# A change to a kernel

A Trainium2 kernel in raw Bass. Each change is traced through the code before it is run; then its result is given, and at the end why.

## The inputs

From the reference program:

~~~python
D_MODEL = 1024
BATCH = 1
SEQ = 512
DEPTH = 2
DEC_BATCH = 8
DEC_SEQ = 4
PAST_LEN = 2048
PAGE_SIZE = 128
N_MIXERS = 2
N_LRU_LAYERS = (DEPTH + 1) // 2
N_SWA_LAYERS = DEPTH // 2
D_RNN = D_MODEL
LRU_BLOCKS = 8
LRU_BLOCK = D_RNN // LRU_BLOCKS
CONV_W = 4
LRU_C = 8.0
N_HEADS = 16
HEAD_DIM = 64
N_KV_HEADS = 2
GROUP = N_HEADS // N_KV_HEADS
WINDOW = 128
BLK = WINDOW
QKV_DIM = (N_HEADS + 2 * N_KV_HEADS) * HEAD_DIM
D_FF = 4 * D_MODEL
ALPHA = (2.0 * DEPTH) ** 0.25
BETA = (8.0 * DEPTH) ** -0.25
LN_EPS = 1e-5
kernel_name = 'hybrid_rglru_swa_sink_decoder_step'
~~~

The reference program's inputs, by name, type and shape:

~~~text
x_prompt: float32 [1, 512, 1024]
x_sample: float32 [8, 4, 1024]
state_lru_h: float32 [1, 8, 1024]
state_lru_conv: float32 [1, 8, 3, 1024]
cache_swa_k: float32 [1, 8, 128, 2, 64]
cache_swa_v: float32 [1, 8, 128, 2, 64]
lru_w_x: float32 [1, 1024, 1024]
lru_b_x: float32 [1, 1024]
lru_w_y: float32 [1, 1024, 1024]
lru_b_y: float32 [1, 1024]
lru_conv_w: float32 [1, 4, 1024]
lru_conv_b: float32 [1, 1024]
lru_w_ga: float32 [1, 8, 128, 128]
lru_b_ga: float32 [1, 8, 128]
lru_w_gi: float32 [1, 8, 128, 128]
lru_b_gi: float32 [1, 8, 128]
lru_lam: float32 [1, 1024]
lru_w_out: float32 [1, 1024, 1024]
lru_b_out: float32 [1, 1024]
swa_w_qkv: float32 [1, 1024, 1280]
swa_b_qkv: float32 [1, 1280]
swa_sinks: float32 [1, 16]
swa_w_o: float32 [1, 1024, 1024]
swa_b_o: float32 [1, 1024]
mlp_w_up: float32 [2, 1024, 4096]
mlp_w_down: float32 [2, 4096, 1024]
ln1_g: float32 [2, 1024]
ln1_b: float32 [2, 1024]
ln2_g: float32 [2, 1024]
ln2_b: float32 [2, 1024]
~~~

## The kernel

This version passes the check below. Parts that the changes do not touch are left out, as marked.

~~~python
import numpy as np
import concourse.bass as bass
from concourse import mybir
from contextlib import ExitStack
F32 = mybir.dt.float32
F32R = mybir.dt.float32r
ALU = mybir.AluOpType
ACT = mybir.ActivationFunctionType
AX = mybir.AxisListType
D = 1024
SEQ, DEC_B, DEC_T = 512, 8, 4
NS = DEC_B * DEC_T
TOK = SEQ + NS
KT = D // 128
DFF = 4 * D
CHUNKS = DFF // 512
WIN = 128
NB = SEQ // WIN
NKV, GRP, HD = 2, 8, 64
CONV = 4
ALPHA = float(4.0 ** 0.25)
EPS = 1e-5
GELU_IN = 1.0 / 0.044715
GELU_OUT = 0.044715 * float(np.sqrt(2.0 / np.pi))
NEG = -1.0e30
HALF = [(0, 256), (256, TOK - 256)]
HW = TOK - 256
VEC = {}
# ... lines 29 to 33 left out
    VEC[_name] = (_at, _cols)
    _at += _cols
NVEC = _at
def step_width(T):
    return WIN + NS if T == 16 else (WIN if T < 4 else 2 * WIN)
def tile_pos(L, h, m):
    return 16 * L + 8 * h + m
BESIDE = [(2,), (3, 4), (5, 6), (7,)]
STAGES = 4
SLOTS = 8
BANKS = 8
def build(nc, xp_t, xs_t, vec, w_y, w_x, w_ga, w_gi, w_out, w_qkv, w_o, w_up, w_down,
          ck_t, cache_k, cache_v, y_t, small, k_p, v_p, k_s, v_s):
    ctx = ExitStack()
    with ctx:
        top = [nc.sbuf_base]
        def place(name, shape, dt, at=None):
            size = int(np.prod(shape[1:])) * 4
            if at is None:
                at = (top[0] + 31) // 32 * 32
                top[0] = at + size
            t = nc.alloc_sbuf_tensor_at(name, shape, dt, offset=at)
            t_at[name] = at
            return t
# ... lines 58 to 66 left out
        vecs = place("vecs", [128, NVEC], F32)
# ... lines 68 to 73 left out
        dv = place("dv", [128, 12, KT], F32)
        tiny = place("tiny", [128, 8, KT], F32)
# ... lines 76 to 112 left out
        def q_tile(i):
            return (q_a if i < 4 else q_b)[:, i % 4, :]
        bank = ctx.enter_context(nc.psum_tensor("bank", [128, BANKS, 512], F32))
        def sem(name):
            return ctx.enter_context(nc.semaphore(name))
        s_vec = sem("vec_loaded")
# ... lines 119 to 126 left out
        s_sp, s_spe = sem("softplus_in"), sem("softplus_exp")
        s_dv = sem("derived_ready")
        s_gsq, s_gin, s_gth, s_gy = sem("gelu_sq"), sem("gelu_in"), sem("gelu_tanh"), sem("gelu_y")
        s_halo, s_conv0, s_conv = sem("halo_ready"), sem("conv_first"), sem("conv_done")
# ... lines 131 to 151 left out
        def V(name, a=0, n=1):
            at = VEC[name][0]
            return vecs[:, at + a:at + a + n]
        reader = []
        mark = {}
        def plan(name, who):
            mark[name] = len(reader)
            reader.extend(who)
# ... lines 160 to 165 left out
        def plan_tiles(name, L):
            plan((name, L, 0, 0), "V" * 2)
            plan((name, L, 0, 2), "V" * 6)
            plan((name, L, 1, 0), "V" * 2)
            plan(("ln", L, 0), "AV")
            plan((name, L, 1, 2), "V" * 6)
        def plan_mlp(l):
            plan(("ln", 2 * l, 1), "AV")
            plan(("up", l), "A" * 8)
            plan(("loop", l), ("V" * 16 + "A" * 8) * (CHUNKS - 1))
            plan_tiles("down", 2 * l + 1)
        def unit_of(name, L, h, m):
            return mark[(name, L, h, 0 if m < 2 else 2)] + (m if m < 2 else m - 2)
# ... lines 179 to 188 left out
        def read_by(n, who):
            return sum(1 for r in reader[:n] if r == who)
# ... lines 191 to 193 left out
        def quad(view, g, j):
            return view[:, 2 * j:2 * j + 2, 512 * g:512 * g + 512]
# ... lines 196 to 198 left out
        def plan_jobs(name, kinds):
            job_at[name] = (len(jobs), ring[0])
            for k in kinds:
                jobs.append((k, ring[0]))
                ring[0] += k == "w"
# ... lines 204 to 215 left out
        def frees(name, end, n=4):
            w = job_at[name][1]
            for k in range(n):
                free_at[w + k] = end
# ... lines 220 to 229 left out
        for g, n in enumerate((4, 4, 2)):
            frees(("qkv", g), mark[("qkv", g, 1)] + n, n)
        def next_jobs(s):
            p, h = s // 2, s % 2
            j = (job_at[("pair", p + 1)] if p < 3 else job_at[("o", 0, 0)])[0]
            return range(j, j + 2) if h == 0 else range(j + 2, j + (5 if p < 3 else 4))
        def next_slabs(name):
            return range(job_at[name][0], job_at[name][0] + 4)
        def score_bank(T):
            return (mark["attention"] + 2 * (T % 2)) % BANKS
        def trans_bank(kb):
            return (mark["attention"] + 4 + kb) % BANKS
        def pv_bank(T):
            return (mark["attention"] + 6 + T % 2) % BANKS
        def mixed(T, dst):
            src = bank[:, pv_bank(T), 0:256]
            if T < 16:
                n, i = T // 4, 2 * (T % 4)
                return (dst[:, i:i + 2, WIN * n:WIN * n + WIN],
                        src.rearrange("p (i q) -> p i q", i=2))
            return (dst[:, :, SEQ:TOK].rearrange("p i (b t) -> p b i t", t=DEC_T),
                    src.rearrange("p (b i t) -> p b i t", b=DEC_B, i=KT))
        @block.sync
        def _(sp):
            def load(j, src, i=None, per=0):
                if i is None:
                    if j >= STAGES:
                        sp.wait_ge(s_wlo, j - STAGES + 1)
                else:
                    sp.wait_ge(s_wlo, i * per + (j - STAGES + 1))
                n = int(np.prod(src.shape[1:]))
                dst = stage[:, j % STAGES, 0:n]
                if len(src.shape) == 3:
                    dst = dst.rearrange("p (k c) -> p k c", k=src.shape[1])
                sp.dma_start(dst, src).then_inc(s_arrived[j % STAGES], 16)
            def load_pair(name, view, c, jj=0):
                for k in range(2):
                    load(job_at[name][0] + jj + k, view[:, 4 * k:4 * k + 4, c:c + 256])
            def load_quad(name, view, g):
                for k in range(4):
                    load(job_at[name][0] + k, quad(view, g, k))
            def load_mlp(l):
                j0 = job_at[("mlp", l)][0]
                for k in range(4):
                    load(j0 + k, quad(uv[l], 0, k))
                with sp.Fori(0, CHUNKS - 1) as i:
                    for k in range(4):
                        load(j0 + 4 + k, dwv[l][:, bass.ds(i * 4 + k, 1), :], i, 8)
                    for k in range(4):
                        load(j0 + 8 + k, uv[l][:, 2 * k:2 * k + 2, bass.ds(i * 512 + 512, 512)], i, 8)
                for k in range(4):
                    load(j0 + 8 * (CHUNKS - 1) + 4 + k, dwv[l][:, 4 * (CHUNKS - 1) + k, :])
            def load_x(k):
                sp.dma_start(acc[:, 2 * k:2 * k + 2, 0:256],
                             xp_t[256 * k:256 * k + 256, 0:256].rearrange("(k p) t -> p k t", p=128))\
                    .then_inc(s_xa[k], 16)
# ... lines 286 to 326 left out
        def split_targets(j):
            kind, w = jobs[j]
            if kind == "g":
                p = (j - 4) // 5
                return gate_hi[:, p % 2, :], gate_lo[:, p % 2, :], stage[:, j % STAGES, 0:512]
            return w_hi[:, w % SLOTS, :], w_lo[:, w % SLOTS, :], stage[:, j % STAGES, :]
        @block.scalar
        def _(act):
            A = nc.scalar.activation
            seq = [0]
            def ordered(ins):
                seq[0] += 1
                ins.then_inc(s_seqA, 1)
                return seq[0]
            def split(js, i=None, per=0, per_units=0, freed=0):
                for j in js:
                    hi, _, raw = split_targets(j)
                    kind, w = jobs[j]
                    if i is None:
                        act.wait_ge(s_arrived[j % STAGES], arrivals[j])
                        if kind == "w" and w >= SLOTS:
                            act.wait_ge(s_unit, free_at[w - SLOTS])
                        if kind == "g" and j >= 14:
                            act.wait_ge(s_unit, mark[("gate", 2 * ((j - 4) // 5) - 3)] + 4)
                    else:
                        act.wait_ge(s_arrived[j % STAGES], i * (16 * per // STAGES) + arrivals[j])
                        act.wait_ge(s_unit, i * per_units + freed)
                    A(hi, raw, ACT.Copy).then_inc(s_whi, 1)
            def unit(n):
                act.wait_ge(s_unit, n + 1)
                return bank[:, n % BANKS, :]
            def x_split(h, ks=range(4)):
                c0, n = HALF[h]
                for k in ks:
                    if h == 0:
                        act.wait_ge(s_xa[k], 16)
                    elif k == 0:
                        act.wait_ge(s_xb, 32)
                    A(x_hi[:, 2 * k:2 * k + 2, c0:c0 + n], acc[:, 2 * k:2 * k + 2, c0:c0 + n], ACT.Copy)\
                        .then_inc(s_xhi, 1)
            act.dma_start(vecs[:, :], vec).then_inc(s_vec, 16)
            x_split(0, [0])
            split([0])
            x_split(0, [1, 2])
            split([1])
            x_split(0, [3])
            split([2, 3])
            act.wait_ge(s_sp, 1)
            A(tiny[:, 2, :], tiny[:, 1, :], ACT.Exp, scale=-1.0).then_inc(s_spe, 1)
            act.wait_ge(s_dv, 1)
            def chain(s):
                p, (_, n) = s // 2, HALF[s % 2]
                m0 = mark[("gate", s)]
                if s >= 1:
                    act.wait_ge(s_p, s)
                for t in range(2):
                    m = 2 * p + t
                    A(th_r[:, t, :n], unit(m0 + 2 * t)[:, :n], ACT.Tanh, bias=dv[:, 0, m:m + 1], scale=0.5)\
                        .then_inc(s_evA, 1)
                    A(th_g[:, t, :n], unit(m0 + 2 * t + 1)[:, :n], ACT.Tanh, bias=dv[:, 1, m:m + 1], scale=0.5)\
                        .then_inc(s_evA, 1)
                act.wait_ge(s_evA, read_by(m0 + 4, "A"))
                for t in range(2):
                    m = 2 * p + t
                    last = ordered(A(decay[:, t, :n], th_r[:, t, :n], ACT.Exp, bias=dv[:, 2, m:m + 1],
                                     scale=dv[:, 2, m:m + 1]))
                act.wait_ge(s_seqA, last)
                for t in range(2):
                    m = 2 * p + t
                    last = ordered(A(th_r[:, t, :n], th_r[:, t, :n], ACT.Tanh, bias=dv[:, 3, m:m + 1],
                                     scale=dv[:, 3, m:m + 1]))
                return last
            def chain_root(s, last):
                _, n = HALF[s % 2]
                act.wait_ge(s_seqA, last)
                A(th_r[:, :, :n], th_r[:, :, :n], ACT.Sqrt).then_inc(s_root, 1)
            def chain_hi(s):
                p, (c0, n) = s // 2, HALF[s % 2]
                act.wait_ge(s_p, s + 1)
                A(m_hi[:, 2 * p:2 * p + 2, c0:c0 + n], z[:, s % 2, :, :n], ACT.Copy).then_inc(s_phi, 1)
            def copy_u(s, t):
                p, h = s // 2, s % 2
                n = HALF[h][1]
                src = unit(mark[("x", s)] + t)
                if h == 1:
                    ordered(A(us[:, t, :, 3:], src[:, 256:n].rearrange("p (b t) -> p b t", t=DEC_T),
                              ACT.Identity, bias=V("b_x", 2 * p + t)))
                A(u[:, t, 3:3 + 256], src[:, 0:256], ACT.Identity, bias=V("b_x", 2 * p + t)).then_inc(s_evA, 1)
            def gelu_in(s, t):
                p, (_, n) = s // 2, HALF[s % 2]
                A(z[:, s % 2, t, :n], unit(mark[("y", s)] + t)[:, :n], ACT.Identity,
                  bias=V("b_y", 2 * p + t)).then_inc(s_evA, 1)
                if t:
                    act.wait_ge(s_evA, read_by(mark[("y", s)] + 2, "A"))
                    if s >= 1:
                        act.wait_ge(s_gy, s)
                    A(sq[:, :, :n], z[:, s % 2, :, :n], ACT.Square).then_inc(s_gsq, 1)
            def gelu_tanh(s):
                _, n = HALF[s % 2]
                act.wait_ge(s_gin, s + 1)
                A(sq[:, :, :n], sq[:, :, :n], ACT.Tanh, scale=GELU_OUT).then_inc(s_gth, 1)
            for s in range(8):
                _, n = HALF[s % 2]
                act.wait_ge(s_halo, s + 1)
                copy_u(s, 0)
                if s:
                    split(next_jobs(s)[:1])
                copy_u(s, 1)
                if s == 0:
                    x_split(1)
                    split([4])
                    act.wait_ge(s_dv, 1)
                    split(next_jobs(s)[:1])
                if s >= 1:
                    gelu_tanh(s - 1)
                if s >= 2:
                    chain_hi(s - 2)
                if s >= 1:
                    last = chain(s - 1)
                act.wait_ge(s_conv, s + 1)
                if s >= 1:
                    act.wait_ge(s_unit, mark[("gate", s - 1)] + 4)
                A(xc_hi[:, :, :n], xc[s % 2][:, :, :n], ACT.Copy).then_inc(s_xchi, 1)
                if s >= 2:
                    act.wait_ge(s_plo, s - 1)
                gelu_in(s, 0)
                if s >= 1:
                    chain_root(s - 1, last)
                gelu_in(s, 1)
                split(next_jobs(s)[1:])
            chain_hi(6)
            split(range(job_at[("o", 0, 1)][0], job_at[("o", 0, 1)][0] + 4))
# ... lines 459 to 461 left out
            def square(L, h, m):
                c0, n = HALF[h]
                pos = tile_pos(L, h, m)
                act.wait_ge(s_s1, pos + 1)
                if pos >= 2:
                    act.wait_ge(s_s2, pos - 1)
                A(sqt[:, pos % 2, :n], acc[:, m, c0:c0 + n], ACT.Square).then_inc(s_sqt, 1)
            def norm_stats(L, h):
                _, n = HALF[h]
                m0 = mark[("ln", L, h)]
                idx = 2 * L + h
                if idx:
                    act.wait_ge(s_xhat, 4 * idx)
                A(mean[:, :n], unit(m0)[:, :n], ACT.Copy).then_inc(s_evA, 1)
                act.wait_ge(s_var, idx + 1)
                A(rstd[:, :n], msq[:, :n], ACT.Sqrt).then_inc(s_std, 1)
            def norm_apply(L, h, beside=lambda t: None):
                c0, n = HALF[h]
                idx = 2 * L + h
                for k in range(KT):
                    act.wait_ge(s_xhat, 4 * idx + k // 2 + 1)
                    g, b = V("ln_g", L * KT + k), V("ln_b", L * KT + k)
                    xhat = acc[:, k, c0:c0 + n]
                    if L < 3:
                        A(x_hi[:, k, c0:c0 + n], xhat, ACT.Identity, bias=b, scale=g).then_inc(s_yhi, 1)
                        if 8 * idx + k >= 2:
                            act.wait_ge(s_ylo, 8 * idx + k - 1)
                        A(y_tmp[:, k % 2, :n], xhat, ACT.Identity, bias=b, scale=g).then_inc(s_y, 1)
                    elif k % 2 == 0:
                        A(xhat, xhat, ACT.Identity, bias=b, scale=g).then_inc(s_yout[0], 1)
                    if k % 2:
                        beside(k // 2)
            def tiles(L, early, late):
                def beside(t):
                    for m in BESIDE[t]:
                        square(L, 1, m)
                    split(late[t:t + 1])
                for m in range(KT):
                    split(early[m:m + 1])
                    square(L, 0, m)
                square(L, 1, 0)
                square(L, 1, 1)
                norm_stats(L, 0)
                norm_apply(L, 0, beside)
            def up(l, q, c=0, i=0):
                c0, n = HALF[q // 4]
                n0 = mark[("up", l)] + 24 * c + q
                t0 = (CHUNKS * l + c) * 8 + q
                act.wait_ge(s_unit, i * 24 + (n0 + 1))
                act.wait_ge(s_hsq, i * 8 + (t0 + 1))
                A(relu[:, q % 2, :n], bank[:, n0 % BANKS, :n], ACT.Relu).then_inc(s_evA, 1)
                act.wait_ge(s_evA, i * 8 + read_by(n0 + 1, "A"))
                A(m_hi[:, q % 4, c0:c0 + n], relu[:, q % 2, :n], ACT.Square).then_inc(s_hhi, 1)
# ... lines 515 to 518 left out
                def beside(t):
                    up(l, t)
                    split(range(j0 + 6 + t, min(j0 + 7 + t, j0 + 8)))
# ... lines 522 to 533 left out
            def qkv(g, h, ts=range(4)):
                c0, n = HALF[h]
                for t in ts:
                    i = 4 * g + t
                    src = unit(mark[("qkv", g, h)] + t)[:, :n]
                    if i < 2:
                        A((k_t if i == 0 else v_t)[:, c0:c0 + n], src, ACT.Identity, bias=V("b_qkv", i))\
                            .then_inc(s_evA, 1)
                    else:
                        bq = dv[:, 4, i - 2:i - 1]
                        if h == 1:
                            ordered(A(q_s[:, :, i - 2, :], src[:, 256:n].rearrange("p (b t) -> p b t", t=DEC_T),
                                      ACT.Identity, bias=bq, scale=HD ** -0.5))
                        A(q_tile(i - 2)[:, c0:c0 + 256], src[:, 0:256], ACT.Identity, bias=bq, scale=HD ** -0.5)\
                            .then_inc(s_evA, 1)
            qj = [job_at[("qkv", g)][0] for g in range(3)]
            split(range(qj[1], qj[1] + 2))
            norm_stats(1, 1)
            def beside_qkv(t):
                qkv(0, 0, [t])
                split(range(qj[1] + 2 + t, min(qj[1] + 3 + t, qj[1] + 4)))
# ... lines 555 to 567 left out
            def exponentials(T):
                w = step_width(T)
                act.wait_ge(s_max, T + 1)
                for e in range(4):
                    pr = probs[:, T % 3, e, 0:w]
                    ordered(A(pr, pr, ACT.Exp, bias=stat[:, T % 2, 1, e:e + 1], accum_out=stat[:, T % 2, 2, e:e + 1]))
                A(stat[:, T % 2, 4, :], stat[:, T % 2, 3, :], ACT.Exp).then_inc(s_exp, 1)
            exponentials(0)
            qkv(2, 0, range(2))
# ... lines 577 to 601 left out
        def _(dve):
            vt = nc.vector
            seq = [0]
            def ordered(ins):
                seq[0] += 1
                ins.then_inc(s_seqV, 1)
                dve.wait_ge(s_seqV, seq[0])
            def split(js, i=None, per=0):
                for j in js:
                    hi, lo, raw = split_targets(j)
                    dve.wait_ge(s_whi, j + 1 if i is None else i * per + (j + 1))
                    vt.tensor_tensor(lo, raw, hi.bitcast(F32), ALU.subtract).then_inc(s_wlo, 1)
            def unit(n):
                dve.wait_ge(s_unit, n + 1)
                return bank[:, n % BANKS, :]
            def x_split(h, ks=range(4)):
                c0, n = HALF[h]
                for k in ks:
                    dve.wait_ge(s_xhi, 4 * h + k + 1)
                    vt.tensor_tensor(x_lo[:, 2 * k:2 * k + 2, c0:c0 + n], acc[:, 2 * k:2 * k + 2, c0:c0 + n],
                                     x_hi[:, 2 * k:2 * k + 2, c0:c0 + n].bitcast(F32), ALU.subtract).then_inc(s_xlo, 1)
            vt.memset(ones[:, :], 1.0 / D).then_inc(s_const, 1)
            vt.memset(zeros[:, :], 0.0).then_inc(s_const, 1)
            vt.memset(tiny[:, 6, :], 0.0).then_inc(s_hsq, 2)
            vt.memset(tiny[:, 7, :], 0.0).then_inc(s_hlo, 2)
            dve.wait_ge(s_vec, 16)
            lam = V("lam", 0, KT)
            ordered(vt.tensor_scalar(tiny[:, 0, :], lam, -1.0, None, ALU.mult))
            vt.tensor_tensor(tiny[:, 1, :], tiny[:, 0, :], lam, ALU.max).then_inc(s_sp, 1)
            vt.tensor_scalar(dv[:, 0, :], V("b_ga", 0, KT), 0.5, None, ALU.mult)
            vt.tensor_scalar(dv[:, 1, :], V("b_gi", 0, KT), 0.5, None, ALU.mult)
            vt.tensor_scalar(dv[:, 4, :], V("b_qkv", 2, KT), HD ** -0.5, None, ALU.mult)
            for L in range(3):
                vt.tensor_scalar(dv[:, 5 + L, :], V("ln_g", L * KT, KT), ALPHA, None, ALU.mult)
                if L == 1:
                    vt.scalar_tensor_tensor(dv[:, 8 + L, :], V("ln_b", L * KT, KT), ALPHA, V("b_o", 0, KT),
                                            ALU.mult, ALU.add)
                else:
                    vt.tensor_scalar(dv[:, 8 + L, :], V("ln_b", L * KT, KT), ALPHA, None, ALU.mult)
            x_split(0, [0])
            split([0])
            x_split(0, [1, 2])
            split([1])
            x_split(0, [3])
            split([2, 3])
            dve.wait_ge(s_spe, 1)
            e, zz, z2, f = (tiny[:, k, :] for k in (2, 3, 4, 5))
            ordered(vt.tensor_scalar(zz, e, 2.0, None, ALU.add))
            ordered(vt.reciprocal(z2, zz))
            ordered(vt.tensor_tensor(zz, e, z2, ALU.mult))
            ordered(vt.tensor_tensor(z2, zz, zz, ALU.mult))
            ordered(vt.tensor_scalar(f, z2, 1.0 / 15.0, None, ALU.mult))
            for k in (13, 11, 9, 7, 5, 3):
                ordered(vt.scalar_tensor_tensor(f, f, 1.0 / k, z2, ALU.add, ALU.mult))
            ordered(vt.scalar_tensor_tensor(f, f, 1.0, zz, ALU.add, ALU.mult))
            ordered(vt.tensor_scalar(f, f, 2.0, None, ALU.mult))
            ordered(vt.tensor_scalar(tiny[:, 0, :], tiny[:, 0, :], 0.0, None, ALU.max))
            ordered(vt.tensor_tensor(f, f, tiny[:, 0, :], ALU.add))
            ordered(vt.tensor_scalar(dv[:, 3, :], f, 2.0, None, ALU.mult))
            vt.tensor_scalar(dv[:, 2, :], f, -4.0, None, ALU.mult).then_inc(s_dv, 1)
            def halo(s):
                p, h = s // 2, s % 2
                if s:
                    dve.wait_ge(s_conv, s)
                if h == 0:
                    vt.memset(u[:, :, 0:3], 0.0).then_inc(s_halo, 1)
                else:
                    at = VEC["conv_state"][0] + 2 * p * DEC_B * 3
                    state = vecs[:, at:at + 2 * DEC_B * 3].rearrange("p (t b k) -> p t b k", t=2, b=DEC_B)
                    for t in range(2):
                        seq[0] += 1
                        vt.tensor_copy(us[:, t, :, 0:3], state[:, t]).then_inc(s_seqV, 1)
                    vt.tensor_copy(u[:, :, 0:3], u[:, :, 256:259]).then_inc(s_halo, 1)
            def gated(s):
                _, n = HALF[s % 2]
                dve.wait_ge(s_evA, read_by(mark[("gate", s)] + 4, "A"))
                vt.scalar_tensor_tensor(th_g[:, :, :n], th_g[:, :, :n], 1.0, xc[s % 2][:, :, :n], ALU.add, ALU.mult)\
                    .then_inc(s_gated, 1)
            def recur(s):
                p, h = s // 2, s % 2
                c0, n = HALF[h]
                dve.wait_ge(s_root, s + 1)
                dve.wait_ge(s_gated, s + 1)
                ordered(vt.scalar_tensor_tensor(th_r[:, :, :n], decay[:, :, :n], 1.0, th_r[:, :, :n],
                                                ALU.add, ALU.mult))
                ordered(vt.scalar_tensor_tensor(th_g[:, :, :n], th_r[:, :, :n], 0.5, th_g[:, :, :n],
                                                ALU.mult, ALU.mult))
                if h == 1:
                    first = slice(256, n, DEC_T)
                    h0 = V("h0", 2 * p * DEC_B, 2 * DEC_B).rearrange("p (t b) -> p t b", t=2)
                    t3 = tiny[:, 6:8, :]
                    ordered(vt.tensor_tensor(t3, decay[:, :, first], h0, ALU.mult))
                    ordered(vt.tensor_tensor(th_g[:, :, first], th_g[:, :, first], t3, ALU.add))
                    ordered(vt.memset(decay[:, :, first], 0.0))
                for t in range(2):
                    m = 2 * p + t
                    init = 0.0 if h == 0 else out_small[:, m, 0:1]
                    ins = vt.tensor_tensor_scan(th_r[:, t, :n], decay[:, t, :n], th_g[:, t, :n], init,
                                                ALU.mult, ALU.add)
                    ins.then_inc(s_scan, 1)
                dve.wait_ge(s_scan, 2 * s + 2)
                for t in range(2):
                    m = 2 * p + t
                    seq[0] += 1
                    vt.tensor_copy(out_small[:, m, 0:1], th_r[:, t, 255:256]).then_inc(s_seqV, 1)
                    if h == 1:
                        seq[0] += 1
                        vt.tensor_copy(out_small[:, m, 1:9], th_r[:, t, 256 + DEC_T - 1:n:DEC_T]).then_inc(s_seqV, 1)
                dve.wait_ge(s_gy, s + 1)
                vt.scalar_tensor_tensor(z[:, s % 2, :, :n], th_r[:, :, :n], 0.5, z[:, s % 2, :, :n],
                                        ALU.mult, ALU.mult).then_inc(s_p, 1)
            def gelu_out(s):
                _, n = HALF[s % 2]
                dve.wait_ge(s_gth, s + 1)
                vt.scalar_tensor_tensor(z[:, s % 2, :, :n], sq[:, :, :n], 1.0, z[:, s % 2, :, :n], ALU.add, ALU.mult)\
                    .then_inc(s_gy, 1)
            halo(0)
            for s in range(8):
                p, h = s // 2, s % 2
                c0, n = HALF[h]
                if s == 0:
                    x_split(1)
                    split([4])
                split(next_jobs(s)[:1])
                if s:
                    gelu_out(s - 1)
                xcs = xc[s % 2]
                dve.wait_ge(s_conv0, s + 1)
                for k in range(1, CONV):
                    for t in range(2):
                        m = 2 * p + t
                        wk = V("conv_w", k * KT + m)
                        ins = vt.scalar_tensor_tensor(xcs[:, t, 0:256], u[:, t, k:k + 256], wk, xcs[:, t, 0:256],
                                                      ALU.mult, ALU.add)
                        if h == 1:
                            seq[0] += 1
                            ins.then_inc(s_seqV, 1)
                            xs = xcs[:, t, 256:n].rearrange("p (b t) -> p b t", t=DEC_T)
                            ins = vt.scalar_tensor_tensor(xs, us[:, t, :, k:k + DEC_T], wk, xs, ALU.mult, ALU.add)
                        if k == CONV - 1 and t == 1:
                            ins.then_inc(s_conv, 1)
                        else:
                            seq[0] += 1
                            ins.then_inc(s_seqV, 1)
                    if k < CONV - 1:
                        dve.wait_ge(s_seqV, seq[0])
                if h == 1:
                    for t in range(2):
                        m = 2 * p + t
                        rows = out_small[:, m, 9:36].rearrange("p (b k) -> p b k", k=3)
                        seq[0] += 2
                        vt.tensor_copy(rows[:, 0, :], u[:, t, 256:259]).then_inc(s_seqV, 1)
                        vt.tensor_copy(rows[:, 1:9, :], us[:, t, :, DEC_T:DEC_T + 3]).then_inc(s_seqV, 1)
                if s < 7:
                    halo(s + 1)
                if s:
                    gated(s - 1)
                    recur(s - 1)
                dve.wait_ge(s_gsq, s + 1)
                vt.scalar_tensor_tensor(sq[:, :, :n], sq[:, :, :n], GELU_IN, z[:, s % 2, :, :n], ALU.add, ALU.mult)\
                    .then_inc(s_gin, 1)
                split(next_jobs(s)[1:])
            split(range(job_at[("o", 0, 1)][0], job_at[("o", 0, 1)][0] + 4))
            gelu_out(7)
            gated(7)
            recur(7)
            def tile_done(L, h, m, src, n_read):
                c0, n = HALF[h]
                if n_read > 8:
                    dve.wait_ge(s_evV, n_read - 8)
                vt.tensor_tensor(acc[:, m, c0:c0 + n], src[:, :n], acc[:, m, c0:c0 + n], ALU.add)\
                    .then_inc(s_evV, 1)
                pos = tile_pos(L, h, m)
# ... lines 775 to 777 left out
                s1 = sums[h][0]
                vt.tensor_tensor(s1[:, :n], acc[:, m, c0:c0 + n], zeros[:, :n] if m == 0 else s1[:, :n], ALU.add)\
                    .then_inc(s_s1, 1)
            def norm_stats(L, h):
                _, n = HALF[h]
                m0 = mark[("ln", L, h)]
                idx = 2 * L + h
                dve.wait_ge(s_evA, read_by(m0 + 1, "A"))
                ordered(vt.tensor_tensor(msq[:, :n], mean[:, :n], mean[:, :n], ALU.mult))
                vt.tensor_tensor(msq[:, :n], unit(m0 + 1)[:, :n], msq[:, :n], ALU.subtract).then_inc(s_evV, 1)
                dve.wait_ge(s_evV, read_by(m0 + 2, "V"))
                vt.tensor_scalar(msq[:, :n], msq[:, :n], 0.0, EPS, ALU.max, ALU.add).then_inc(s_var, 1)
            def norm_apply(L, h, beside=lambda t: None):
                c0, n = HALF[h]
                idx = 2 * L + h
                def pair(a, t):
                    return a[:, 2 * t:2 * t + 2, c0:c0 + n]
                def wide(a):
                    return a[:, 0:n].rearrange("p (o n) -> p o n", o=1).broadcast_to([128, 2, n])
                def low(k):
                    if L == 3:
                        return
                    dve.wait_ge(s_y, 8 * idx + k + 1)
                    vt.tensor_tensor(x_lo[:, k, c0:c0 + n], y_tmp[:, k % 2, :n],
                                     x_hi[:, k, c0:c0 + n].bitcast(F32), ALU.subtract).then_inc(s_ylo, 1)
# ... lines 803 to 805 left out
                dve.wait_ge(s_std, idx + 1)
                ordered(vt.reciprocal(rstd[:, :n], rstd[:, :n]))
                for t in range(4):
                    if t >= 2:
# ... lines 810 to 817 left out
            def add_tile(name, L, h, m):
                n0 = unit_of(name, L, h, m)
                tile_done(L, h, m, unit(n0), read_by(n0 + 1, "V"))
            def tiles(name, L, early, late):
                def beside(t):
                    if t:
                        split(late[t - 1:t])
                    for m in BESIDE[t]:
                        add_tile(name, L, 1, m)
# ... lines 827 to 833 left out
                norm_apply(L, 0, beside)
                split(late[3:])
            def up(l, q, c=0, i=0):
                c0, n = HALF[q // 4]
                n0 = mark[("up", l)] + 24 * c + q
                t0 = (CHUNKS * l + c) * 8 + q
                dve.wait_ge(s_evA, i * 8 + read_by(n0 + 1, "A"))
                dve.wait_ge(s_hlo, i * 8 + (t0 + 1))
                vt.tensor_tensor(h_sq[:, q % 2, :n], relu[:, q % 2, :n], relu[:, q % 2, :n], ALU.mult)\
                    .then_inc(s_hsq, 1)
                dve.wait_ge(s_hhi, i * 8 + (t0 + 1))
                dve.wait_ge(s_hsq, i * 8 + (t0 + 3))
                vt.tensor_tensor(m_lo[:, q % 4, c0:c0 + n], h_sq[:, q % 2, :n],
                                 m_hi[:, q % 4, c0:c0 + n].bitcast(F32), ALU.subtract).then_inc(s_hlo, 1)
            def mlp(l):
# ... lines 849 to 851 left out
                def beside(t):
                    if t:
                        up(l, t - 1)
                        split(range(j0 + 5 + t, min(j0 + 6 + t, j0 + 8)))
# ... lines 856 to 859 left out
                with dve.Fori(0, CHUNKS - 1) as i:
                    for q in range(16):
# ... lines 862 to 867 left out
                        vt.tensor_tensor(acc[:, q % 8, c0:c0 + n], bank[:, n0 % BANKS, :n],
                                         acc[:, q % 8, c0:c0 + n], ALU.add).then_inc(s_evV, 1)
                    for q in range(8):
                        if q % 2 == 0:
# ... lines 872 to 883 left out
            def mask_max(T):
# ... lines 885 to 891 left out
                if T < 16:
                    mk = V("mask", 2 * WIN - w, w).rearrange("p (o c) -> p o c", o=1).broadcast_to([128, 4, w])
                    vt.tensor_tensor(pr, src, mk, ALU.add).then_inc(s_sm, 1)
                else:
                    mk = V("mask_rows", 0, 2 * w).rearrange("p (b c) -> p b c", b=2)
                    for v in range(2):
                        ins = vt.tensor_tensor(pr[:, 2 * v:2 * v + 2, :], src[:, 2 * v:2 * v + 2, :], mk, ALU.add)
                        if v == 0:
                            seq[0] += 1
                            ins.then_inc(s_seqV, 1)
                    ins.then_inc(s_sm, 1)
                sink = V("sinks", 4 * (T % 4), 4) if T < 16 else V("sink_rows", 0, 4)
                dve.wait_ge(s_sm, T + 1)
                ordered(vt.tensor_reduce(st[:, 0, :], pr, AX.X, ALU.max))
                ordered(vt.tensor_tensor(st[:, 0, :], st[:, 0, :], sink, ALU.max))
                seq[0] += 1
                vt.tensor_tensor(st[:, 3, :], sink, st[:, 0, :], ALU.subtract).then_inc(s_seqV, 1)
                vt.tensor_scalar(st[:, 1, :], st[:, 0, :], -1.0, None, ALU.mult).then_inc(s_max, 1)
            def denominators(T):
                st = stat[:, T % 2]
                dve.wait_ge(s_exp, T + 1)
                ordered(vt.tensor_tensor(st[:, 5, :], st[:, 2, :], st[:, 4, :], ALU.add))
                ordered(vt.reciprocal(st[:, 6, :], st[:, 5, :]))
                if T >= 2:
                    dve.wait_ge(s_pt, T - 1)
# ... lines 917 to 943 left out
        @block.gpsimd
        def _(pool):
            pt = nc.gpsimd
            seq = [0]
            pool.wait_ge(s_vec, 16)
            def residual0(h):
                c0, n = HALF[h]
                for k in range(KT):
                    pool.wait_ge(s_xlo, 4 * h + k // 2 + 1)
                    ins = pt.tensor_scalar(acc[:, k, c0:c0 + n], acc[:, k, c0:c0 + n], ALPHA, V("b_out", k),
                                           ALU.mult, ALU.add)
                    if k < KT - 1:
                        ins.then_inc(s_seqP, 1)
                ins.then_inc(s_res0, 1)
            residual0(0)
            residual0(1)
            def low_product(s):
                p, (c0, n) = s // 2, HALF[s % 2]
                pool.wait_ge(s_phi, s + 1)
                pt.tensor_tensor(m_lo[:, 2 * p:2 * p + 2, c0:c0 + n], z[:, s % 2, :, :n],
                                 m_hi[:, 2 * p:2 * p + 2, c0:c0 + n].bitcast(F32), ALU.subtract).then_inc(s_plo, 1)
            for s in range(8):
                p, h = s // 2, s % 2
                c0, n = HALF[h]
                pool.wait_ge(s_evA, read_by(mark[("x", s)] + 2, "A"))
                if s >= 2:
                    pool.wait_ge(s_gated, s - 1)
                    pool.wait_ge(s_xclo, s - 1)
                xcs = xc[s % 2]
                for t in range(2):
                    m = 2 * p + t
                    ins = pt.tensor_scalar(xcs[:, t, 0:256], u[:, t, 0:256], V("conv_w", m), V("conv_b", m),
                                           ALU.mult, ALU.add)
                    if h == 1:
                        ins.then_inc(s_seqP, 1)
                        ins = pt.tensor_scalar(xcs[:, t, 256:n].rearrange("p (b t) -> p b t", t=DEC_T),
                                               us[:, t, :, 0:DEC_T], V("conv_w", m), V("conv_b", m),
                                               ALU.mult, ALU.add)
                    if t == 0:
                        ins.then_inc(s_seqP, 1)
                ins.then_inc(s_conv0, 1)
                if s >= 2:
                    low_product(s - 2)
                pool.wait_ge(s_xchi, s + 1)
                if s:
                    pool.wait_ge(s_unit, mark[("gate", s - 1)] + 4)
                pt.tensor_tensor(xc_lo[:, :, :n], xcs[:, :, :n], xc_hi[:, :, :n].bitcast(F32), ALU.subtract)\
                  .then_inc(s_xclo, 1)
            low_product(6)
            low_product(7)
            def add_square(L, h, m):
                _, n = HALF[h]
                pos = tile_pos(L, h, m)
                s2 = sums[h][1]
                pool.wait_ge(s_sqt, pos + 1)
                if pos:
                    pool.wait_ge(s_s2, pos)
                pt.tensor_tensor(s2[:, :n], sqt[:, pos % 2, :n], zeros[:, :n] if m == 0 else s2[:, :n], ALU.add)\
                  .then_inc(s_s2, 1)
            def centre(L, h):
                c0, n = HALF[h]
                pool.wait_ge(s_evA, read_by(mark[("ln", L, h)] + 1, "A"))
                for t in (2, 3):
                    pair = acc[:, 2 * t:2 * t + 2, c0:c0 + n]
                    wide = mean[:, 0:n].rearrange("p (o n) -> p o n", o=1).broadcast_to([128, 2, n])
                    pt.tensor_tensor(pair, pair, wide, ALU.subtract).then_inc(s_cent, 1)
            def residual(L, h):
                c0, n = HALF[h]
                idx = 2 * L + h
                for k in range(KT):
                    a = acc[:, k, c0:c0 + n]
                    if L < 3:
                        pool.wait_ge(s_y, 8 * idx + k + 1)
                        pt.tensor_scalar(a, a, dv[:, 5 + L, k:k + 1], dv[:, 8 + L, k:k + 1], ALU.mult, ALU.add)\
                          .then_inc(s_res, 1)
                    elif k % 2:
                        pool.wait_ge(s_xhat, 4 * idx + k // 2 + 1)
                        pt.tensor_scalar(a, a, V("ln_g", L * KT + k), V("ln_b", L * KT + k), ALU.mult, ALU.add)\
                          .then_inc(s_yout[1], 1)
            def tiles(L):
                for pos in range(2 * KT):
                    if pos == KT + 2:
                        centre(L, 0)
                    add_square(L, pos // KT, pos % KT)
            def after_tiles(L):
                centre(L, 1)
                residual(L, 0)
                residual(L, 1)
            def mlp(l):
                after_tiles(2 * l)
                tiles(2 * l + 1)
                after_tiles(2 * l + 1)
# ... lines 1036 to 1052 left out
        def _(pe):
            mm = nc.tensor.matmul
            def free_bank(n):
                prev = n - BANKS
                if prev >= floor[0]:
                    who = reader[prev]
                    pe.wait_ge(s_evA if who == "A" else s_evV, read_by(prev + 1, who))
            floor = [0]
            def product(n, width, pieces):
                out = bank[:, n % BANKS, :width]
                last = len(pieces) - 1
                for k, (wh, wl, xh, xl) in enumerate(pieces):
                    mm(out, wh, xh, start=(k == 0), stop=False)
                    mm(out, wh, xl, start=False, stop=False)
                    ins = mm(out, wl, xh, start=False, stop=(k == last))
                ins.then_inc(s_unit, 1)
            def slab(w0, k, off):
                s = (w0 + k) % SLOTS
                return w_hi[:, s, off:off + 128], w_lo[:, s, off:off + 128]
            def act_cols(hi, lo, k, h):
                c0, n = HALF[h]
                return hi[:, k, c0:c0 + n], lo[:, k, c0:c0 + n]
            def pair_unit(n, w0, t, h):
                free_bank(n)
                product(n, HALF[h][1], [(*slab(w0, k // 4, 256 * (k % 4) + 128 * t), *act_cols(x_hi, x_lo, k, h))
                                        for k in range(KT)])
            def quad_pieces(w0, t, h, hi=x_hi, lo=x_lo):
                return [(*slab(w0, k // 2, 512 * (k % 2) + 128 * t), *act_cols(hi, lo, k, h)) for k in range(KT)]
            def down_pieces(w0, m, h):
                return [(*slab(w0, k, 128 * m), *act_cols(m_hi, m_lo, k, h)) for k in range(4)]
            def gates(s):
                p, h = s // 2, s % 2
                n = HALF[h][1]
                pe.wait_ge(s_wlo, job_at[("gates", p)][0] + 1)
                pe.wait_ge(s_xclo, s + 1)
                for t in range(2):
                    for g in range(2):
                        n0 = mark[("gate", s)] + 2 * t + g
                        free_bank(n0)
                        off = 256 * t + 128 * g
                        product(n0, n, [(gate_hi[:, p % 2, off:off + 128], gate_lo[:, p % 2, off:off + 128],
                                         xc_hi[:, t, :n], xc_lo[:, t, :n])])
            def norm_sums(L, h):
                _, n = HALF[h]
                n0 = mark[("ln", L, h)]
                pe.wait_ge(s_s1, tile_pos(L, h, 7) + 1)
                free_bank(n0)
                mm(bank[:, n0 % BANKS, :n], ones[:, :], sums[h][0][:, :n], start=True, stop=True).then_inc(s_unit, 1)
                pe.wait_ge(s_s2, tile_pos(L, h, 7) + 1)
                free_bank(n0 + 1)
                mm(bank[:, (n0 + 1) % BANKS, :n], ones[:, :], sums[h][1][:, :n], start=True, stop=True)\
                    .then_inc(s_unit, 1)
# ... lines 1105 to 1126 left out
                    def pieces0(t):
                        return [(*slab(w0, k // 4, 256 * (k % 4) + 128 * t), *act_cols(x_hi, x_lo, k, 0))
                                for k in range(KT)]
# ... lines 1130 to 1143 left out
            def project(l, between={}):
                L = 2 * l
# ... lines 1146 to 1170 left out
            def mlp(l):
# ... lines 1172 to 1195 left out
                L = 2 * l + 1
# ... lines 1197 to 1205 left out
            def scores(T):
# ... lines 1207 to 1209 left out
                if T < 16:
# ... lines 1211 to 1213 left out
                    for v in range(2):
                        for e in range(2):
                            ins = mm(bank[:, b0 + v, 256 * e:256 * e + w],
                                     q_tile(2 * (T % 4) + e)[HD * v:HD * v + HD, WIN * n:WIN * n + WIN],
                                     k_t[HD * v:HD * v + HD, lo:lo + w], start=True, stop=True)
                else:
                    for v in range(2):
                        for bq in range(2):
                            for j in range(4):
                                b = 4 * bq + j
                                out = bank[32 * j:32 * j + 32, b0 + v, 256 * bq:256 * bq + WIN + NS]
                                qs = q_s[HD * v:HD * v + HD, b, :, :]
                                mm(out[:, 0:WIN], qs, kc_t[HD * v:HD * v + HD, b, :], start=True, stop=True)
                                ins = mm(out[:, WIN:WIN + NS], qs, k_t[HD * v:HD * v + HD, SEQ:TOK],
                                         start=True, stop=True)
                ins.then_inc(s_sc, 1)
            def transposes(T):
                w = step_width(T)
                pe.wait_ge(s_diag, T + 1)
                if T:
                    pe.wait_ge(s_pt_read, T)
                for kb in range(2 if w > WIN else 1):
                    wk = min(WIN, w - WIN * kb)
                    for e in range(4):
                        ins = mm(bank[0:wk, trans_bank(kb), 128 * e:128 * e + 128],
                                 probs[:, T % 3, e, WIN * kb:WIN * kb + wk], scale_by[:, T % 2, e, :],
                                 start=True, stop=True)
                ins.then_inc(s_pt, 1)
# ... lines 1242 to 1317 left out
def kernel(x_prompt, x_sample, state_lru_h, state_lru_conv, cache_swa_k, cache_swa_v,
# ... lines 1319 to 1333 left out
    def tiles(a):
        a = a.reshape(-1, a.shape[-1] // 128, 128)
        return a.transpose(2, 0, 1).reshape(128, -1)
    def tiles_first(a):
        return a.reshape(-1, KT, 128).transpose(2, 1, 0).reshape(128, -1)
# ... lines 1339 to 1346 left out
    sinks = swa_sinks.reshape(NKV, GRP)
# ... lines 1348 to 1350 left out
        "b_ga": tiles(lru_b_ga.reshape(1, D)), "b_gi": tiles(lru_b_gi.reshape(1, D)), "lam": tiles(lru_lam),
        "b_out": tiles(lru_b_out), "b_o": tiles(swa_b_o),
        "ln_g": tiles(np.stack([ln1_g[0], ln2_g[0], ln1_g[1], ln2_g[1]])),
        "ln_b": tiles(np.stack([ln1_b[0], ln2_b[0], ln1_b[1], ln2_b[1]])),
        "b_qkv": tiles(swa_b_qkv[:, cols]), "h0": tiles_first(state_lru_h[0]),
# ... lines 1356 to 1360 left out
    vec = np.ascontiguousarray(np.concatenate([parts[n] for n in VEC], axis=1))
# ... lines 1362 to 1373 left out
    args = [nc.dram_tensor(k, v.shape, mybir.dt.from_np(v.dtype), kind="ExternalInput").ap()
            for k, v in arrays.items()]
    args += [nc.dram_tensor(k, s, F32, kind="ExternalOutput").ap() for k, s in outs.items()]
# ... lines 1377 to 1388 left out
~~~

## The check

Each version is built for the chip and then run in the instruction-level simulator with its race detector on. The run must end, and the outputs must be finite and agree with the reference within bounds. A version can fail by a data race, a semaphore race, a deadlock, NaN or inf, wrong values, a read of memory that it has not written, or a refusal by the build. The simulator fills memory that was never written with NaN and refuses most reads of bytes that still belong to an earlier tile.

## Change 1, to the kernel above

~~~diff
--- before.py
+++ after.py
@@ -364,15 +364,16 @@
                         act.wait_ge(s_xb, 32)
                     A(x_hi[:, 2 * k:2 * k + 2, c0:c0 + n], acc[:, 2 * k:2 * k + 2, c0:c0 + n], ACT.Copy)\
                         .then_inc(s_xhi, 1)
-            act.dma_start(vecs[:, :], vec).then_inc(s_vec, 16)
             x_split(0, [0])
+            late = VEC["sinks"][0]
+            act.dma_start(vecs[:, 0:late], vec[:, 0:late]).then_inc(s_vec, 16)
             split([0])
             x_split(0, [1, 2])
             split([1])
             x_split(0, [3])
             split([2, 3])
-            act.wait_ge(s_sp, 1)
-            A(tiny[:, 2, :], tiny[:, 1, :], ACT.Exp, scale=-1.0).then_inc(s_spe, 1)
+            act.wait_ge(s_vec, 16)
+            act.dma_start(vecs[:, late:NVEC], vec[:, late:NVEC]).then_inc(s_vec, 16)
             act.wait_ge(s_dv, 1)
             def chain(s):
                 p, (_, n) = s // 2, HALF[s % 2]
@@ -435,8 +436,11 @@
                 if s == 0:
                     x_split(1)
                     split([4])
+                    split(next_jobs(s)[:1])
+                    act.wait_ge(s_sp, 1)
+                    A(tiny[:, 2, :], tiny[:, 1, :], ACT.Exp, scale=-1.0).then_inc(s_spe, 1)
+                if s == 1:
                     act.wait_ge(s_dv, 1)
-                    split(next_jobs(s)[:1])
                 if s >= 1:
                     gelu_tanh(s - 1)
                 if s >= 2:
@@ -624,41 +628,41 @@
             vt.memset(zeros[:, :], 0.0).then_inc(s_const, 1)
             vt.memset(tiny[:, 6, :], 0.0).then_inc(s_hsq, 2)
             vt.memset(tiny[:, 7, :], 0.0).then_inc(s_hlo, 2)
-            dve.wait_ge(s_vec, 16)
-            lam = V("lam", 0, KT)
-            ordered(vt.tensor_scalar(tiny[:, 0, :], lam, -1.0, None, ALU.mult))
-            vt.tensor_tensor(tiny[:, 1, :], tiny[:, 0, :], lam, ALU.max).then_inc(s_sp, 1)
-            vt.tensor_scalar(dv[:, 0, :], V("b_ga", 0, KT), 0.5, None, ALU.mult)
-            vt.tensor_scalar(dv[:, 1, :], V("b_gi", 0, KT), 0.5, None, ALU.mult)
-            vt.tensor_scalar(dv[:, 4, :], V("b_qkv", 2, KT), HD ** -0.5, None, ALU.mult)
-            for L in range(3):
-                vt.tensor_scalar(dv[:, 5 + L, :], V("ln_g", L * KT, KT), ALPHA, None, ALU.mult)
-                if L == 1:
-                    vt.scalar_tensor_tensor(dv[:, 8 + L, :], V("ln_b", L * KT, KT), ALPHA, V("b_o", 0, KT),
-                                            ALU.mult, ALU.add)
-                else:
-                    vt.tensor_scalar(dv[:, 8 + L, :], V("ln_b", L * KT, KT), ALPHA, None, ALU.mult)
             x_split(0, [0])
             split([0])
             x_split(0, [1, 2])
             split([1])
             x_split(0, [3])
             split([2, 3])
-            dve.wait_ge(s_spe, 1)
-            e, zz, z2, f = (tiny[:, k, :] for k in (2, 3, 4, 5))
-            ordered(vt.tensor_scalar(zz, e, 2.0, None, ALU.add))
-            ordered(vt.reciprocal(z2, zz))
-            ordered(vt.tensor_tensor(zz, e, z2, ALU.mult))
-            ordered(vt.tensor_tensor(z2, zz, zz, ALU.mult))
-            ordered(vt.tensor_scalar(f, z2, 1.0 / 15.0, None, ALU.mult))
-            for k in (13, 11, 9, 7, 5, 3):
-                ordered(vt.scalar_tensor_tensor(f, f, 1.0 / k, z2, ALU.add, ALU.mult))
-            ordered(vt.scalar_tensor_tensor(f, f, 1.0, zz, ALU.add, ALU.mult))
-            ordered(vt.tensor_scalar(f, f, 2.0, None, ALU.mult))
-            ordered(vt.tensor_scalar(tiny[:, 0, :], tiny[:, 0, :], 0.0, None, ALU.max))
-            ordered(vt.tensor_tensor(f, f, tiny[:, 0, :], ALU.add))
-            ordered(vt.tensor_scalar(dv[:, 3, :], f, 2.0, None, ALU.mult))
-            vt.tensor_scalar(dv[:, 2, :], f, -4.0, None, ALU.mult).then_inc(s_dv, 1)
+            def derive():
+                lam = V("lam", 0, KT)
+                ordered(vt.tensor_scalar(tiny[:, 0, :], lam, -1.0, None, ALU.mult))
+                vt.tensor_tensor(tiny[:, 1, :], tiny[:, 0, :], lam, ALU.max).then_inc(s_sp, 1)
+                vt.tensor_scalar(dv[:, 0, :], V("b_ga", 0, KT), 0.5, None, ALU.mult)
+                vt.tensor_scalar(dv[:, 1, :], V("b_gi", 0, KT), 0.5, None, ALU.mult)
+                vt.tensor_scalar(dv[:, 4, :], V("b_qkv", 2, KT), HD ** -0.5, None, ALU.mult)
+                for L in range(3):
+                    vt.tensor_scalar(dv[:, 5 + L, :], V("ln_g", L * KT, KT), ALPHA, None, ALU.mult)
+                    if L == 1:
+                        vt.scalar_tensor_tensor(dv[:, 8 + L, :], V("ln_b", L * KT, KT), ALPHA, V("b_o", 0, KT),
+                                                ALU.mult, ALU.add)
+                    else:
+                        vt.tensor_scalar(dv[:, 8 + L, :], V("ln_b", L * KT, KT), ALPHA, None, ALU.mult)
+                dve.wait_ge(s_spe, 1)
+                e, zz, z2, f = (tiny[:, k, :] for k in (2, 3, 4, 5))
+                ordered(vt.tensor_scalar(zz, e, 2.0, None, ALU.add))
+                ordered(vt.reciprocal(z2, zz))
+                ordered(vt.tensor_tensor(zz, e, z2, ALU.mult))
+                ordered(vt.tensor_tensor(z2, zz, zz, ALU.mult))
+                ordered(vt.tensor_scalar(f, z2, 1.0 / 15.0, None, ALU.mult))
+                for k in (13, 11, 9, 7, 5, 3):
+                    ordered(vt.scalar_tensor_tensor(f, f, 1.0 / k, z2, ALU.add, ALU.mult))
+                ordered(vt.scalar_tensor_tensor(f, f, 1.0, zz, ALU.add, ALU.mult))
+                ordered(vt.tensor_scalar(f, f, 2.0, None, ALU.mult))
+                ordered(vt.tensor_scalar(tiny[:, 0, :], tiny[:, 0, :], 0.0, None, ALU.max))
+                ordered(vt.tensor_tensor(f, f, tiny[:, 0, :], ALU.add))
+                ordered(vt.tensor_scalar(dv[:, 3, :], f, 2.0, None, ALU.mult))
+                vt.tensor_scalar(dv[:, 2, :], f, -4.0, None, ALU.mult).then_inc(s_dv, 1)
             def halo(s):
                 p, h = s // 2, s % 2
                 if s:
@@ -716,6 +720,7 @@
                 vt.scalar_tensor_tensor(z[:, s % 2, :, :n], sq[:, :, :n], 1.0, z[:, s % 2, :, :n], ALU.add, ALU.mult)\
                     .then_inc(s_gy, 1)
             halo(0)
+            dve.wait_ge(s_vec, 16)
             for s in range(8):
                 p, h = s // 2, s % 2
                 c0, n = HALF[h]
@@ -754,6 +759,9 @@
                         vt.tensor_copy(rows[:, 1:9, :], us[:, t, :, DEC_T:DEC_T + 3]).then_inc(s_seqV, 1)
                 if s < 7:
                     halo(s + 1)
+                if s == 0:
+                    derive()
+                    dve.wait_ge(s_vec, 32)
                 if s:
                     gated(s - 1)
                     recur(s - 1)
@@ -956,7 +964,6 @@
                         ins.then_inc(s_seqP, 1)
                 ins.then_inc(s_res0, 1)
             residual0(0)
-            residual0(1)
             def low_product(s):
                 p, (c0, n) = s // 2, HALF[s % 2]
                 pool.wait_ge(s_phi, s + 1)
@@ -989,6 +996,8 @@
                     pool.wait_ge(s_unit, mark[("gate", s - 1)] + 4)
                 pt.tensor_tensor(xc_lo[:, :, :n], xcs[:, :, :n], xc_hi[:, :, :n].bitcast(F32), ALU.subtract)\
                   .then_inc(s_xclo, 1)
+                if s == 0:
+                    residual0(1)
             low_product(6)
             low_product(7)
             def add_square(L, h, m):
~~~

### Trace

1. The diff, hunk by hunk.
 - ACT preamble: `act.dma_start(vecs[:, :], vec)` becomes `vecs[:, 0:late]`, placed after `x_split(0, [0])`, with `late = VEC["sinks"][0]`. The `s_sp` wait and the Exp on `tiny` leave; a wait `s_vec >= 16` and a second DMA of `vecs[:, late:NVEC]` enter. The following `act.wait_ge(s_dv, 1)` is a context line.
 - ACT loop: at `s == 0`, `split(next_jobs(s)[:1])`, the wait on `s_sp` and the Exp with `s_spe`; the in-loop `s_dv` wait moves to `s == 1`.
 - DVE preamble: the `s_vec` wait, the `dv` and `tiny` arithmetic leave; they become `derive()`.
 - DVE before the loop: `dve.wait_ge(s_vec, 16)` after `halo(0)`.
 - DVE loop: at `s == 0`, after `halo(1)`, `derive()` and `dve.wait_ge(s_vec, 32)`.
 - Pool: `residual0(1)` moves from before the loop to the end of trip 0.

2. Split DMA. ACT runs `x_split(0, [0])`, whose only wait is `act.wait_ge(s_xa[0], 16)`, fed by `load_x` on the sync queue, then issues the first DMA. The second is issued after `act.wait_ge(s_vec, 16)`. Can increments of two DMAs mix in one count? The Trainium skill's DMA page warns that two DMAs in flight on one semaphore can satisfy a wait early, and that only the full 16 means landed. Here the second one is not issued until 16 has been reached, so 16 comes from the first alone and 32 means both. The column ranges `[0, late)` and `[late, NVEC)` are disjoint and cover the tensor. Nothing mixes.

3. Which names lie below `late`? The order in `VEC` is in lines left out. Early readers include Pool with `V("b_out", k)` after `s_vec >= 16`, ACT with `b_x` and `b_y`, and DVE with `lam`, `b_ga` and others in `derive()`. Their positions relative to `sinks` cannot be confirmed from the printed lines, so no finding rests on this.

4. ACT preamble after the DMA. `split([0])` waits on `s_arrived[0]`, the other splits and `x_split` calls likewise on loads. For jobs 0 to 3, `load` takes the branch `j >= STAGES` as false, so no release is needed. ACT reaches `act.wait_ge(s_vec, 16)`, passes when the first DMA lands, issues the second, and arrives at the unchanged `act.wait_ge(s_dv, 1)`.

5. Question: who raises `s_dv`, and can it happen before ACT moves on? The only printed increment is the last line of the derived constants, `vt.tensor_scalar(dv[:, 2, :], f, -4.0, None, ALU.mult).then_inc(s_dv, 1)`, now inside `derive()`. `derive()` is called only at `if s == 0: derive()` in the DVE loop. Before that increment it has `dve.wait_ge(s_spe, 1)`.

6. Who raises `s_spe`? The Exp on `tiny[:, 2, :]`. Before the change it stood in front of the `s_dv` wait: ACT waited for `s_sp`, computed Exp, raised `s_spe`, and then waited for `s_dv`. Now it stands in ACT's loop at `s == 0`, after `copy_u(0, 1)`, `x_split(1)`, `split([4])` and `split(next_jobs(0)[:1])`. All of that follows the wait of step 4 in ACT's program order. The cycle is: ACT waits on `s_dv`; `s_dv` needs DVE to pass `s_spe`; `s_spe` needs ACT to pass `s_dv`.

7. Does the diff really leave that wait? The hunk header gives 15 old and 16 new lines. Old: three context lines, the removed DMA, six context lines from `x_split(0, [0])` to `split([2, 3])`, two removed, then `act.wait_ge(s_dv, 1)`, `def chain(s):` and its first line: 15. New: 3 + 1 + 2 + 5 + 2 + 3 = 16. The wait is counted on both sides and remains. The second hunk moves only the other `s_dv` wait, the one inside the loop.

8. Where DVE stops in fact. After the memsets it runs `x_split(0, ...)` and `split([0])` to `split([2, 3])`, fed by ACT's increments of `s_xhi` to 4 and `s_whi` to 4. `halo(0)` has no wait at `s = 0`. `s_vec >= 16` passes. In trip 0, `x_split(1)` waits `s_xhi >= 4 * 1 + 0 + 1 = 5`; the fifth increment comes from ACT's `x_split(1)` inside its loop. ACT is held at `s_dv`, so DVE never gets as far as `derive()`. The cycle therefore closes even earlier than `s_spe`: `s_dv` needs DVE past `s_xhi = 5`, which needs ACT past `s_dv`. Could an initial value help, as the memset increments of 2 do for `s_hsq` and `s_hlo`? `s_dv` has no such seed in the printed code.

9. Other engines. Pool finishes `residual0(0)` as `s_xlo` reaches 4, since k = 7 waits for `0 + 3 + 1 = 4`, and then blocks in trip 0 on `s_evA`, which ACT raises only in `copy_u`. PE can fill units for x but `s_evA` stays still, and the gates wait for `s_xclo`. Sync is held by `s_wlo`, which stands at 4. None of them raises `s_dv`.

10. The moved `residual0(1)`. It waits `s_xlo >= 5` to 8 and then rewrites `acc` half 1, after the ACT and DVE reads that those counts certify; `s_res0` still comes from the last instruction of each call. Is its write ahead of any other reader of `acc`? The deferral makes it later, and later consumers are in partly omitted lines. This place is not reached in a run, so it does not change the order of faults.

11. Races on the way to the stop. Half 0 of `acc` is read by ACT (`s_xhi`) and DVE (`s_xlo`) before Pool writes it, with Pool waiting on `s_xlo`. The second DMA writes only columns from `late` on; ACT itself reads none before the block. An early read of `b_out` above `late` would come first, but that depends on the unseen table and nothing printed supports it.

12. Weighing. The remaining `act.wait_ge(s_dv, 1)` before the loop, with both producers of its condition moved behind it, is certain on every schedule: ACT stops there, DVE stops at `s_xhi >= 5`. The alternatives need unseen facts about `VEC`. The forecast is a hang with all engines waiting.

Verdict before the run: it deadlocks (chance of passing: 2 in 100).

### Result

The version deadlocked.

~~~text
DeadlockException: Deadlock detected!
simulate(): machine quiescent with 29 timeline(s) still parked — deadlock:
  core 0 I-124: parked on SemWait { wait: SyncWait { sync_type: semaphore, id: 111, ant_name: Some("slab_lo_done"), wait_mode: sem_ge_imm, wait_value: Some(5), wait_reg: None }, receive_overhead_ns: 0 }
  core 0 I-2006: parked on SemWait { wait: SyncWait { sync_type: semaphore, id: 115, ant_name: Some("x_hi_done"), wait_mode: sem_ge_imm, wait_value: Some(5), wait_reg: None }, receive_overhead_ns: 7 }
  core 0 I-4081: parked on SemWait { wait: SyncWait { sync_type: semaphore, id: 113, ant_name: Some("read_by_scalar"), wait_mode: sem_ge_imm, wait_value: Some(2), wait_reg: None }, receive_overhead_ns: 35 }
[cut]
~~~

## Trying a fix

Steps 6 to 8 found it: `act.wait_ge(s_dv, 1)` before `def chain(s):`. DVE's `x_hi_done` 5 is step 8's; Pool's `read_by_scalar` 2 is step 9's `s_evA`; `slab_lo_done` 5 is likely sync's `s_wlo`. ACT's own line is cut. The loop wait at `s == 1` suffices.

~~~diff
--- before.py
+++ after.py
@@ -375,5 +375,4 @@
             act.wait_ge(s_vec, 16)
             act.dma_start(vecs[:, late:NVEC], vec[:, late:NVEC]).then_inc(s_vec, 16)
-            act.wait_ge(s_dv, 1)
             def chain(s):
                 p, (_, n) = s // 2, HALF[s % 2]
~~~

ACT now enters trip 0, raises `s_xhi` to 5 and `s_evA` to 2, then computes Exp after `s_sp`. DVE finishes `derive()`, and ACT's wait in trip 1 precedes `chain(0)`, its first printed reader of `dv`. The remaining risk is the unseen `VEC` order: a name read before `s_vec` reaches 32 may lie at or above `late`. A left-out reader of `acc` half 1 is a smaller risk. Both seem unlikely. Chance of passing: 87 in 100.

The patched version passed the check.

The run confirms that deleting the one line ends the deadlock and that no second fault lay behind it in the simulator; the patched version was not run on a chip. The patch cures the fault and gives up nothing of the change. It does not show the left-out order of `VEC`, nor which queue the `slab_lo_done` line belongs to. The try marks sync as likely; sync's `load` of job 8 waits for 5, and PE's wait in `gates(0)` asks for 5 as well if job 4 is the first gate job, as `(j - 4) // 5` suggests. No other printed place needs mending.

## Why change 1 failed

The rule comes from the code: a wait must not precede, on its own queue, work that its increment depends on. In the earlier kernel the same wait stood safely, because the Exp preceded it and DVE did all the derivation before its loop, needing nothing from behind the wait. A chip would hang too (not run); the Trainium skill's hang page lists an unsatisfiable set of semaphore waits as a cause.

The trace in hindsight. The forecast was right. Steps 5 to 8 decided it, step 7 by recounting the hunk to show that the wait remains, step 8 by finding where DVE really stops.

One false phrase, step 9: "which ACT raises only in `copy_u`". ACT also raises `s_evA` in `chain`, `gelu_in`, `norm_stats`, `up` and `qkv`; what holds is that `copy_u` gives the first increments, none of them reached.

Step 3 and part of step 11 left the order of `VEC`, in left-out lines, open, and step 10 left later readers of `acc` open. Of these the failing run reaches only Pool's reads of `b_out` in `residual0(0)`, and what it reported is the deadlock. The patched version keeps the split DMA and the moved `residual0(1)`, and met no fault in the simulator.

To carry over. When a producer chain is moved later in its queues, as here from a preamble into a loop, look for every remaining wait on its semaphore, and check that none stands on a queue ahead of work which that chain needs from the same queue.
